# A change to a kernel

A Trainium2 kernel in raw Bass. Each change is traced through the code before it is run; then its result is given, and at the end why.

## The inputs

From the reference program:

~~~python
D_MODEL = 1024
BATCH = 1
SEQ = 512
DEPTH = 2
DEC_BATCH = 8
DEC_SEQ = 8
PAST_LEN = 512
PAGE_SIZE = 128
HEAD_DIM = 64
ML_HEADS = 4
RW_HEADS = 4
NSA_HEADS = 8
NSA_KV_HEADS = 2
NSA_GROUP = NSA_HEADS // NSA_KV_HEADS
ML_WIDTH = ML_HEADS * HEAD_DIM
RW_WIDTH = RW_HEADS * HEAD_DIM
NSA_WIDTH = NSA_HEADS * HEAD_DIM
KV_WIDTH = NSA_KV_HEADS * HEAD_DIM
MIX_WIDTH = ML_WIDTH + RW_WIDTH + NSA_WIDTH
ML_CHUNK = 64
ML_CONV = 4
ML_NORM_EPS = 1e-6
RW_LORA_W = 64
RW_LORA_A = 64
RW_LORA_G = 128
RW_GN_EPS = 64e-5
CMP_LEN = 32
CMP_STRIDE = 16
CMP_HID = 128
SEL_BLOCK = 64
SEL_TOPN = 8
WINDOW = 512
Q_BLOCK = 64
ROPE_THETA = 10000.0
D_FF = 2816
N_EXPERTS = 8
TOP_K = 2
D_EXP = 1408
RMS_EPS = 1e-6
NEG = -1e30
SEL_NEG = -1e9
FORCE_BONUS = 1e3
ML_COLS = 4 * ML_WIDTH + 2 * ML_HEADS
RW_COLS = 3 * RW_WIDTH + RW_LORA_W + RW_LORA_A + RW_LORA_G
NSA_COLS = NSA_WIDTH + 6 * KV_WIDTH + 3 * NSA_HEADS
N_IN = ML_COLS + RW_COLS + NSA_COLS
~~~

The reference program's inputs, by name, type and shape:

~~~text
x_prompt: float32 [1, 512, 1024]
x_sample: float32 [8, 8, 1024]
cache_nsa_kv: float32 [2, 40, 128, 4, 2, 64]
cache_win_kv: float32 [2, 8, 512, 2, 2, 64]
state_mlstm_C: float32 [2, 8, 4, 64, 64]
state_mlstm_n: float32 [2, 8, 4, 64]
state_mlstm_m: float32 [2, 8, 4]
state_mlstm_conv: float32 [2, 8, 3, 512]
state_rwkv_S: float32 [2, 8, 4, 64, 64]
state_rwkv_shift: float32 [2, 8, 1024]
page_table: int32 [8, 4]
norm_mix_w: float32 [2, 1024]
w_in: float32 [2, 1024, 3360]
ml_conv_w: float32 [2, 4, 512]
ml_conv_b: float32 [2, 512]
ml_b_i: float32 [2, 4]
ml_b_f: float32 [2, 4]
ml_norm_w: float32 [2, 256]
rw_mu: float32 [2, 1024]
rw_w0: float32 [2, 256]
rw_w2: float32 [2, 64, 256]
rw_a0: float32 [2, 256]
rw_a2: float32 [2, 64, 256]
rw_g2: float32 [2, 128, 256]
rw_k_k: float32 [2, 256]
rw_k_a: float32 [2, 256]
rw_r_k: float32 [2, 4, 64]
rw_ln_w: float32 [2, 256]
rw_ln_b: float32 [2, 256]
nsa_cmp_pos: float32 [2, 2, 32, 64]
nsa_cmp_w1: float32 [2, 2, 2048, 128]
nsa_cmp_w2: float32 [2, 2, 128, 64]
w_out: float32 [2, 1024, 1024]
norm_ffn_w: float32 [2, 1024]
ffn_w1: float32 [1, 1024, 2816]
ffn_w3: float32 [1, 1024, 2816]
ffn_w2: float32 [1, 2816, 1024]
moe_router: float32 [1, 1024, 8]
moe_w1: float32 [1, 8, 1024, 1408]
moe_w3: float32 [1, 8, 1024, 1408]
moe_w2: float32 [1, 8, 1408, 1024]
norm_final_w: float32 [1024]
~~~

## The kernel

This version passes the check below. Parts that the changes do not touch are left out, as marked.

~~~python
from contextlib import ExitStack
import numpy as np
import concourse.bass as bass
from concourse import mybir
F32 = mybir.dt.float32
F32R = mybir.dt.float32r
I32 = mybir.dt.int32
ALU = mybir.AluOpType
ACT = mybir.ActivationFunctionType
AX = mybir.AxisListType
P = 128
D = 1024
KD = D // P
SEQ = 512
NB = 8
TS = 8
NS_TOK = NB * TS
T = SEQ + NS_TOK
HALF = T // 2
PT = SEQ // P
TILES = [(i * P, P) for i in range(PT)] + [(SEQ, NS_TOK)]
DEPTH = 2
PAST = 512
PAGES = PAST // P
HD = 64
# ... lines 26 to 29 left out
FC = 11
NEG = -1e30
SCALE = HD ** -0.5
CQ, CK, CV, CO = 0, 2, 4, 6
CR, CWA, CRK, CRV, CG = 8, 10, 11, 13, 15
CNQ, CCK, CCV, CSK, CSV, CWK, CWV, CGATE = 16, 20, 21, 22, 23, 24, 25, 26
NCH = 27
# ... lines 37 to 121 left out
class Chain:
    def __init__(self, eng, sem):
        self.eng, self.sem, self.n = eng, sem, 0
    def __call__(self, ins, *signals):
# ... lines 126 to 128 left out
        for s in signals:
            self.eng.sem_inc(s, 1)
# ... lines 131 to 145 left out
def build(nc, A):
    with ExitStack() as ctx:
        sems = {}
        FIRST = ("mix_norm", "proj_", "w_in_", "conv_", "shift_", "f_", "exp_args", "m_rows", "rows_", "m_out", "ml_",
# ... lines 150 to 152 left out
        def S(name):
            if name not in sems:
                part = name.startswith(FIRST)
                if part or name.startswith(SECOND):
                    if used[part] == len(shared):
                        shared.append(ctx.enter_context(nc.semaphore(f"part_{len(shared)}")))
                    sems[name] = shared[used[part]]
                    used[part] += 1
                else:
                    sems[name] = ctx.enter_context(nc.semaphore(name))
            return sems[name]
# ... lines 164 to 176 left out
        cols_buf = put_at("cols_buf", NCH * T, place["cols"])
        small = put_at("small", 1400, place["small"])
        h_buf = put_at("h_buf", 5 * 2 * 256, place["h"])
        arena = put_at("arena", ARENA, place["arena"])
        page_buf = put_at("page_buf", NB * PAGES, place["page"], I32, 1)
        UNIT = FC * P
# ... lines 183 to 189 left out
        ps_buf = ctx.enter_context(nc.psum_tensor("ps_buf", [P, 8, 512], F32))
# ... lines 191 to 193 left out
        ident = tb("ident")
# ... lines 195 to 200 left out
        cols = cols_buf[:, :].rearrange("p (k t) -> p k t", t=T)
        HB = h_buf[:, :].rearrange("p (m i c) -> p m i c", m=2, i=5)
# ... lines 203 to 234 left out
        def bank(i, n=512, rows=P):
            return ps_buf[0:rows, i, 0:n]
        sync = nc.sync
# ... lines 238 to 244 stand in the diff
        rwpad = sp1.take(8, 1 + SEQ + NB * 9)
        def pad_p(pad, c, h, j, n=SEQ):
# ... lines 247 to 252 left out
        GT = sp2.take(5, P)
        qs = sp2.take(2, T)
        qmask = sp2.take(NB, NS_TOK)
        v1 = sp2.take(5, 260)
        wk = sp2.take(5, 256)
        DT = sp2.take(512)
        STb = sp2.take(512)
        Cp = sp2.take(260)
# ... lines 261 to 278 left out
        TK = tk_flat.rearrange("p (i c) -> p i c", i=5)
        XU = sp3.take(2, 256)
        S0 = sp3.take(256)
        mid = sp3.take(2, 4)
        RW_AT = (0, CR * T)
        M1 = [cols_buf[:, c:c + 1024].rearrange("p (h c) -> p h c", h=4) for c in RW_AT]
        M2 = [cols_buf[:, c + 1024:c + 2048].rearrange("p (h c) -> p h c", h=4) for c in RW_AT]
        Dm = [cols_buf[:, c + 2048:c + 2560] for c in RW_AT]
        Dt = [cols_buf[:, c + 2560:c + 3072] for c in RW_AT]
        S0s = sp3.take(2, NB, P)
        rmask = sp3.take(NB, 64)
# ... lines 290 to 294 left out
        def kr(j, i, which, n, lo=0, hi=P):
            o = 2 * TILES[i][0] + which * n
            return KR[lo:hi, j, o:o + n]
# ... lines 298 to 324 left out
        qrot = Space(cols_buf, 0, 4 * T).take(4, T)
        sp6 = Space(arena, 9 * UNIT, XL_AT)
# ... lines 327 to 333 left out
        htmp = Space(cols_buf, 2 * FC * T, NCH * T).take(2, T)
        def raw(slot, nk):
            return arena[:, slot * UNIT:slot * UNIT + nk * P]
# ... lines 337 to 346 stand in the diff
        def halves(v):
            return v.rearrange("p (a t) -> p a t", a=2)
# ... lines 349 to 353 left out
        def unit_products(slot, nk, size, xh, xl, b, before=None):
            wh = part(slot, 0, nk, size).rearrange("p (k c) -> p k c", c=P)
            wl = part(slot, 1, nk, size).rearrange("p (k c) -> p k c", c=P)
            for k in range(nk):
                if before:
                    before(k)
                for n_, (w, m) in enumerate(((wh, xh), (wh, xl), (wl, xh))):
                    f_, l_ = k == 0 and n_ == 0, k == nk - 1 and n_ == 2
# ... lines 362 to 364 left out
        def meet(eng, who):
            eng.drain().then_inc(S("phase_ended"), 1)
            meets[who] += 1
            eng.wait_ge(S("phase_ended"), 3 * meets[who])
        def norm_act(a, tag, rs, final=False):
            ac = nc.scalar
            for k in range(KD):
# ... lines 372 to 377 stand in the diff
                for k in range(KD):
                    ac.wait_ge(S(tag + "_scaled"), k + 1)
                    a(ac.copy(XH[:, k, :], ntmp[:, k % 3, :]), S(tag + "_hi"))
        def norm_pe(tag):
            for k in range(KD):
                nc.tensor.wait_ge(S(tag + "_squares"), k + 1)
                last = wide(6, tb("ones"), squares[:, k, :], k == 0, k == KD - 1)
# ... lines 385 to 400 left out
        def proj_sp(l):
            for c in range(NCH):
                if c >= 3:
                    sync.wait_ge(S("proj_split"), c - 2)
                sync.dma_start(raw(c % 3, KD), A["w_in"][l * NCH + c].rearrange("p k c -> p (k c)"))\
                    .then_inc(S(f"w_in_{c % 3}"), 16)
        def proj_hi(a, c):
# ... lines 408 to 418 stand in the diff
                if c >= 3:
                    nc.tensor.wait_ge(S("proj_out"), c - 2)
                b = 2 + 2 * (c % 3)
                unit_products(c % 2, KD, KD * P, XH, XL, b,
# ... lines 423 to 430 stand in the diff
                    proj_hi(a, c + 2)
# ... lines 432 to 434 left out
                if c < 4 or 8 <= c < 16:
                    pad, k, h = (qkpad, c, 3) if c < 4 else (rwpad, c - 8, 1)
                    a(nc.scalar.copy(pad[:, k, h:h + HALF], bank(b, HALF)))
                    a(nc.scalar.copy(pad[:, k, h + HALF:h + SEQ], bank(b + 1, rest)))
                    a(nc.scalar.copy(pad_s(pad, k, h, h), s64), S("proj_out"))
# ... lines 440 to 443 left out
                else:
                    a(nc.scalar.copy(halves(cols[:, c, :]), two(b)), S("proj_out"))
# ... lines 446 to 488 left out
        def rows_dve(v):
# ... lines 490 to 521 left out
            v(ve.tensor_tensor(til(RT), G[0:4, 0:SEQ].rearrange("p (c t) -> p c t", t=P),
                               seg12[0:4, 0, 0:4].unsqueeze(2).to_broadcast([4, 4, P]), ALU.add))
            v(ve.tensor_tensor(seg(RT), G[0:4, SEQ:T].rearrange("p (b t) -> p b t", t=TS),
                               seg12[0:4, 0, 4:12].unsqueeze(2).to_broadcast([4, NB, TS]), ALU.add), S("exp_args"))
            v(ve.tensor_copy(seg12[0:4, 2, 0:4], R[0:4, RM, P - 1:SEQ:P]))
            v(ve.tensor_copy(seg12[0:4, 2, 4:12], R[0:4, RM, SEQ + TS - 1:T:TS]), S("m_out"))
        def rows_act(a):
            ac = nc.scalar
            ac.wait_ge(S("rows_start"), 1)
            a(ac.activation(G[96:120, :], cols[64:88, CGATE, :], ACT.Sigmoid))
            ac.wait_ge(S("f_abs"), 1)
# ... lines 533 to 562 stand in the diff
                    last = pe.matmul(o, ident[0:n, 0:n], mask, start=False, stop=True)
                last.then_inc(S("ml_logd"), 1)
                for h in range(4):
                    j, f = h // 2, h % 2
                    last = pe.matmul(ps_buf[0:n, 1 + f, j * n:j * n + n], cols[64 * f:64 * f + 64, CK + j, t0:t0 + n],
                                     cols[64 * f:64 * f + 64, CQ + j, t0:t0 + n], start=True, stop=True)
# ... lines 569 to 572 left out
                else:
                    pe.wait_ge(S("ml_state"), i + 1)
                for j in range(2):
                    o = ps_buf[0:n, 3, j * 130:j * 130 + 130]
                    if i < 4:
                        pe.matmul(o, qs[:, j, t0:t0 + n], Cp[:, j * 130:j * 130 + 130], start=True, stop=False)
# ... lines 579 to 585 left out
                    for f in range(2):
                        last = pe.matmul(ps_buf[0:n, 3, j * 130 + 65 * f:j * 130 + 65 * f + 65],
                                         STb[0:n, (2 * f + j) * n:(2 * f + j) * n + n],
                                         v1[0:n, i, (2 * j + f) * 65:(2 * j + f) * 65 + 65], start=False, stop=f == 1)
                last.then_inc(S("ml_num"), 1)
                if i < 4:
                    for j in range(2):
                        last = pe.matmul(ps_buf[:, 4, j * 130:j * 130 + 130], wk[:, i, 128 * j:128 * j + 128],
                                         v1[:, i, 130 * j:130 * j + 130], start=True, stop=True)
                    last.then_inc(S("ml_add"), 1)
                else:
                    for j in range(2):
                        pe.wait_ge(S("ml_vm"), j + 1)
                        for g in range(3):
                            nb = min(3, NB - 3 * g)
                            last = pe.matmul(ps_buf[:, 4 + g, 0:nb * 130], wk[0:64, 4, 128 * j:128 * j + 128],
                                             vm[0:64, 3 * g:3 * g + nb, :], start=True, stop=True)
                        last.then_inc(S("ml_add"), 1)
        def ml_act(a):
# ... lines 605 to 611 stand in the diff
                                    bias=GT[0:n, i, h:h + 1]))
                ac.sem_inc(S("ml_D"), 1)
                if i < 4:
# ... lines 615 to 623 stand in the diff
            v(ve.tensor_copy(gates[:, 0:4, :], GT[:, 0:4, 96:120]))
            ve.wait_ge(S("ml_spread"), 1)
# ... lines 626 to 639 stand in the diff
                ve.wait_ge(S("ml_kq"), i + 1)
                ve.wait_ge(S("ml_D"), i + 1)
# ... lines 642 to 644 left out
                if i == 4:
                    ve.wait_ge(S("ml_qmask_used"), 1)
                    v(ve.tensor_tensor(qmask, qs[:, 1, SEQ:T].unsqueeze(1).to_broadcast([P, NB, NS_TOK]),
# ... lines 648 to 652 left out
                v(ve.tensor_tensor(den[0:n, 0:4], den[0:n, 0:4], GT[0:n, i, 64:68], ALU.max))
                v(ve.reciprocal(den[0:n, 4:8], den[0:n, 0:4]))
                v(ve.tensor_tensor(HB[0:n, 0, i, :].rearrange("p (h d) -> p h d", h=4), num[:, :, 0:HD],
                                   den[0:n, 4:8].unsqueeze(2).to_broadcast([n, 4, HD]), ALU.mult))
# ... lines 657 to 663 left out
                else:
# ... lines 665 to 673 left out
                    ve.sem_inc(S("ml_final"), 1)
        def rwprep_pe():
# ... lines 676 to 698 left out
            for i, (t0, n) in enumerate(TILES):
                if i >= 2:
                    pe.wait_ge(S("rw_rows_out"), i - 1)
# ... lines 702 to 707 left out
        def rwprep_act(a):
# ... lines 709 to 714 left out
            ac.sem_inc(S("rw_kk_len"), 1)
# ... lines 716 to 727 left out
            ac.sem_inc(S("rw_g_out"), 1)
# ... lines 729 to 736 left out
        def rwprep_dve(v):
# ... lines 738 to 766 left out
            ve.sem_inc(S("rw_cum"), 1)
# ... lines 768 to 792 left out
            for i, (t0, n) in enumerate(TILES):
                ve.wait_ge(S("rw_rows"), i + 1)
                b = 6 - 2 * (i % 2)
                v(ve.tensor_copy(TK[0:n, i, 0:512], ps_buf[0:n, b, 0:512]))
                v(ve.tensor_copy(TK[0:n, i, 512:768], ps_buf[0:n, b + 1, 0:256]), S("rw_rows_out"))
# ... lines 798 to 800 left out
        def rw_pe():
            pe = nc.tensor
            rounds = [0, 0]
# ... lines 804 to 811 stand in the diff
                            lo, hi = 64 * f, 64 * f + 64
                            last = pe.matmul(ps_buf[0:n, 4 * s_ + b + f, j * 2 * n:(j + 1) * 2 * n], m[lo:hi, j, t0:t0 + n],
                                             KR[lo:hi, j, 2 * t0:2 * t0 + 2 * n], start=True, stop=True)
                        last.then_inc(S(sig), 1)
                for s_, i in enumerate(group):
                    n = TILES[i][1]
                    pe.wait_ge(S("rw_D1"), i + 1)
                    for q in range(4):
                        last = pe.transpose(ps_buf[0:n, 4 * s_, q * n:q * n + n], Dt[s_][0:n, q * n:q * n + n], ident[0:n, 0:n])
                    last.then_inc(S("rw_D1T"), 1)
                n, L = TILES[group[0]][1], levels(group[0])
                for k in range(1, L):
                    for s_ in range(len(group)):
                        rounds[s_] += 1
                        pe.wait_ge(S(f"rw_level_{s_}"), rounds[s_])
                        for q in range(4):
                            last = pe.matmul(ps_buf[0:n, 4 * s_, q * n:q * n + n], M1[s_][0:n, q, 0:n],
# ... lines 829 to 841 left out
        def rw_tile_pe(i, s_):
            pe = nc.tensor
            t0, n = TILES[i]
            pe.wait_ge(S("rw_inv"), i + 1)
            if i < 4:
                pe.wait_ge(S("rw_state"), i + 1)
            else:
                pe.wait_ge(S("rw_state_in"), 16)
            for j in range(2):
                o = ps_buf[0:n, 3, P * j:P * j + P]
                if i < 4:
                    pe.matmul(o, kr(j, i, 0, n), S0[:, P * j:P * j + P], start=True, stop=False)
                else:
                    pe.wait_ge(S("rw_kmask"), j + 1)
                    for b in range(NB):
                        last = pe.matmul(o, kmask[:, b, :], S0s[:, j, b, :], start=b == 0, stop=False)
                    last.then_inc(S("rw_kmask_used"), 1)
                for f in range(2):
                    c = P * j + 64 * f
# ... lines 861 to 866 stand in the diff
                last = pe.matmul(ps_buf[0:n, 3, 256 + 64 * h:256 + 64 * h + 64], Dt[s_][0:n, q * n:q * n + n],
                                 XU[0:n, 0, 64 * h:64 * h + 64], start=True, stop=True)
            last.then_inc(S("rw_U"), 1)
# ... lines 870 to 894 stand in the diff
                    pe.wait_ge(S("rw_umask"), j + 1)
                    for g in range(2):
                        o = ps_buf[:, 2 * j + g, 0:512]
                        pe.matmul(o, TK[0:n, i, P * j:P * j + P], umask[0:n, 4 * g:4 * g + 4, :], start=True, stop=False)
# ... lines 899 to 904 stand in the diff
            rounds = [0, 0]
            for group in RW_GROUPS:
                n, L = TILES[group[0]][1], levels(group[0])
                mask = tb("rwp" if n == P else "rws", n)[:, 0:2 * n].unsqueeze(1).to_broadcast([n, 2, 2 * n])
                def lev(k):
                    return tb("lev", n)[:, P * k:P * k + n].unsqueeze(1).to_broadcast([n, 4, n])
# ... lines 911 to 916 left out
                for s_, i in enumerate(group):
                    ve.wait_ge(S("rw_prods"), i + 1)
                    masked(M1, s_, 0)
                    v(ve.tensor_tensor(q4(Dt[s_]), M1[s_][0:n, :, 0:n], lev(0), ALU.mult))
# ... lines 921 to 948 left out
                ve.sem_inc(S("rw_inv"), 1)
                if pair:
                    grow(2, Dt, 1, S("rw_inv"))
                for i in group:
                    rw_tile_dve(v, i)
        def rw_tile_dve(v, i):
            ve = nc.vector
            t0, n = TILES[i]
            def spread(dst, j, which, sig):
                v(ve.tensor_tensor(dst, kr(j, 4, which, 64).unsqueeze(1).to_broadcast([P, NB, 64]),
                                   tb("segbt").rearrange("p (b t) -> p b t", b=NB), ALU.mult), S(sig))
            if i == 4:
                spread(kmask, 0, 0, "rw_kmask")
                spread(rmask, 0, 1, "rw_rmask")
                ve.wait_ge(S("rw_kmask_used"), 1)
# ... lines 964 to 982 stand in the diff
                        ve.wait_ge(S("rw_add"), 1)
                    for m, src in ((umask, XU[0:64, 1, P * j:P * j + P]), (vmask, TK[0:64, 4, 512 + P * j:512 + P * j + P])):
                        v(ve.tensor_tensor(m[0:64], src.unsqueeze(1).to_broadcast([64, NB, P]),
                                           tb("segsb", 64).unsqueeze(2).to_broadcast([64, NB, P]), ALU.mult))
                    ve.sem_inc(S("rw_umask"), 1)
                ve.wait_ge(S("rw_add"), 2)
                for j in range(2):
                    for g in range(2):
                        w = S0s[:, j, 4 * g:4 * g + 4, :]
                        v(ve.tensor_tensor(w, w, ps_buf[:, 2 * j + g, 0:512].rearrange("p (b c) -> p b c", b=4), ALU.add))
                    v(ve.tensor_tensor(S0s[:, j], S0s[:, j], prod[:, j, 4:12].unsqueeze(2).to_broadcast([P, NB, P]), ALU.mult))
                ve.sem_inc(S("rw_final"), 1)
        def head_norm_var(v, m):
            ve = nc.vector
            hb = h_buf[:, 1280 * m:1280 * m + 1280].rearrange("p (g d) -> p g d", d=HD)
# ... lines 998 to 1000 left out
            v(ve.tensor_tensor(hb, hb, mean.unsqueeze(2).to_broadcast([P, 20, HD]), ALU.subtract))
# ... lines 1002 to 1004 left out
        def head_norm_scale(v, m):
            ve = nc.vector
            hb = h_buf[:, 1280 * m:1280 * m + 1280].rearrange("p (g d) -> p g d", d=HD)
            var = n64b[:, 20 * m:20 * m + 20]
            ve.wait_ge(S("hn_root"), m + 1)
            v(ve.reciprocal(var, var))
# ... lines 1011 to 1016 stand in the diff
                for j in range(2):
# ... lines 1018 to 1030 left out
            a(nc.scalar.activation(var, var, ACT.Sqrt), S("hn_root"))
        def hn_pe():
# ... lines 1033 to 1038 stand in the diff
                        o = ps_buf[:, b, t0:t0 + n] if i < 4 else ps_buf[:, b + 1, 0:n]
                        last = pe.transpose(o, HB[0:n, m, i, P * j:P * j + P], ident[0:n, 0:n])
                    last.then_inc(S("hn_T"), 1)
        ROPED = [(CNQ, 0), (CNQ + 1, 1), (CNQ + 2, 2), (CNQ + 3, 3), (CSK, None), (CWK, None)]
        def cmp_pe():
            pe = nc.tensor
            for r_, (c, _) in enumerate(ROPED):
# ... lines 1046 to 1050 left out
            for w, c in enumerate((CSV, CWV)):
                for i, (t0, n) in enumerate(TILES):
                    o = ps_buf[0:n, 2 * w, i * P:i * P + P] if i < 4 else ps_buf[0:n, 2 * w + 1, 0:P]
                    last = pe.transpose(o, cols[:, c, t0:t0 + n], ident)
# ... lines 1055 to 1083 left out
        def cmp_act(a):
# ... lines 1085 to 1093 left out
            ac.sem_inc(S("at_vrows_out"), 1)
# ... lines 1095 to 1102 left out
        def cmp_dve(v):
# ... lines 1104 to 1117 left out
            for j in range(2):
# ... lines 1119 to 1122 left out
                ve.sem_inc(S("cmp_in"), 1)
# ... lines 1124 to 1151 left out
        def at_pe():
            pe = nc.tensor
            def scores(u):
                i, br, g, h = UNITS[u]
                t0, n, b = P * i, width(u), u % 3
# ... lines 1157 to 1230 left out
        def at_dve(v):
            ve = nc.vector
            for s_ in range(NU + 5):
# ... lines 1234 to 1257 left out
                if ends_branch(s_ - 4):
# ... lines 1259 to 1264 left out
                    for g in range(2):
                        dst = oacc[:, i, :, 64 * g:64 * g + 64]
                        src = ps_buf[:, 5 + br, 256 * g:256 * g + 256].rearrange("p (h d) -> p h d", h=4)
# ... lines 1268 to 1273 left out
                    ve.sem_inc(S("at_acc"), 1)
# ... lines 1275 to 1280 left out
        def sa_pe():
# ... lines 1282 to 1299 left out
            def turn(u):
# ... lines 1301 to 1305 left out
                pe.transpose(ps_buf[0:64, 5, 0:P], Sb[:, u % 3, SEQ:T], ident).then_inc(S("sa_T"), 1)
# ... lines 1307 to 1377 left out
        def sa_dve(v):
# ... lines 1379 to 1423 left out
            for g in range(2):
                v(ve.tensor_tensor(osamp[:, :, 64 * g:64 * g + 64],
                                   ps_buf[:, 7, 128 * g:128 * g + 128].rearrange("p (q d) -> p q d", q=2),
                                   sgate[:, :, g, 0].unsqueeze(2).to_broadcast([P, 2, HD]), ALU.mult))
# ... lines 1428 to 1440 left out
            for q in range(2):
# ... lines 1442 to 1453 stand in the diff
                    nc.scalar.wait_ge(S("wo_x"), k - 1)
                a(nc.scalar.copy(split_v[:, k % 2, :], hmix[:, k, :]), S("wo_x_hi"))
                if k < 3:
                    wo_hi(a, k)
# ... lines 1458 to 1471 stand in the diff
                if c >= 3:
                    nc.tensor.wait_ge(S("wo_out"), c - 2)
                b = 2 * (c % 3)
                unit_products(c % 3, KD, UNIT, XH, XL, b,
# ... lines 1476 to 1544 left out
        def nk_of(u):
            return KD if u < 2 * FC else FC
        def ex_sp(e):
            for u in range(NUN):
                sync.wait_ge(S("g_raw_free"), e * NUN + (u + 1))
                src = A["w13"][e * 2 * FC + u] if u < 2 * FC else A["w2"][e * KD + (u - 2 * FC)]
                sync.dma_start(raw(u % 3, nk_of(u)), src).then_inc(S(f"g_raw_in_{u % 3}"), 16)
        def ex_act(a, e):
            ac = nc.scalar
# ... lines 1554 to 1560 stand in the diff
                    ac.wait_ge(S("g_h"), e * FC + (f + 1))
                    a(ac.activation(halves(sg[:, f % 2, :]), two(0), ACT.Silu), S("g_silu"))
# ... lines 1563 to 1569 stand in the diff
                pe.wait_ge(S("g_w_ready"), e * NUN + (u + 1))
                if u < 2 * FC:
# ... lines 1572 to 1576 left out
                    unit_products(u % 3, KD, UNIT, XH, XL, 2 * w)\
# ... lines 1578 to 1608 left out
        def iteration_ends(eng, tag):
            eng.drain().then_inc(S(tag + "_arrived"), 1)
            eng.wait_ge(S(tag + "_go"), 1)
            eng.sem_inc(S(tag + "_left"), 1)
        def clear(tag):
# ... lines 1614 to 1627 left out
            sync.sem_inc(S(tag + "_go"), 1)
# ... lines 1629 to 1642 left out
        with nc.Block() as block:
            @block.vector
            def _(eng):
# ... lines 1646 to 1649 left out
                eng.sem_inc(S("g_out_free"), FREE_OUT)
                eng.sem_inc(S("g_h"), 2)
                with eng.Fori(0, DEPTH) as l:
# ... lines 1653 to 1674 left out
                    meet(eng, "dve")
# ... lines 1676 to 1681 left out
            def _(eng):
                a = Chain(eng, S("act_chain"))
                eng.wait_ge(S("g_in"), 80)
                with eng.Fori(0, DEPTH) as l:
                    eng.wait_ge(S("small_in"), 48)
                    norm_act(a, "mix_norm", rstd)
                    proj_act(a)
                    meet(eng, "act")
                    rows_act(a)
# ... lines 1691 to 1696 stand in the diff
                    meet(eng, "act")
                    at_act(a)
                    meet(eng, "act")
                    sa_act(a)
                    meet(eng, "act")
# ... lines 1702 to 1708 stand in the diff
                    iteration_ends(eng, "layer")
                norm_act(Chain(eng, S("g_chain_act")), "g_fin", rstd, final=True)
            @block.gpsimd
            def _(eng):
# ... lines 1713 to 1718 stand in the diff
                        ex_pool(Chain(eng, S("g_chain_ex_pool")), e + 2 * l)
                        eng.sem_clear(S("g_chain_ex_pool"))
                    iteration_ends(eng, "layer")
            @block.tensor
            def _(eng):
                eng.wait_ge(S("g_in"), 80)
                eng.sem_inc(S("g_unit_done"), FREE_PARTS)
                with eng.Fori(0, DEPTH) as l:
                    norm_pe("mix_norm")
                    proj_pe()
                    meet(eng, "pe")
                    ml_pe()
                    meet(eng, "pe")
# ... lines 1732 to 1750 left out
            def _(eng):
                eng.dma_start(tab[:, :], A["tab"]).then_inc(S("g_in"), 16)
                eng.dma_start(x, A["x"]).then_inc(S("g_in"), 16)
                eng.dma_start(router, A["router"]).then_inc(S("g_in"), 16)
                eng.dma_start(nfin, A["nfin"]).then_inc(S("g_in"), 16)
                eng.dma_start(page_buf[:, :], A["pages"]).then_inc(S("g_in"), 16)
                eng.sem_inc(S("g_raw_free"), FREE_RAW)
                with eng.Fori(0, DEPTH) as l:
                    one = lambda name, k: A[name][bass.ds(k, 1)]
                    def ld(dst, name, k, sem):
                        eng.dma_start(dst, A[name][k]).then_inc(S(sem), 16)
# ... lines 1762 to 1767 left out
                    eng.dma_start(A["o_state"][l], state_out).then_inc(S("state_outs"), 16)
                    eng.wait_ge(S("phase_ended"), 3)
# ... lines 1770 to 1772 left out
                    eng.dma_start(A["o_m"][l], seg12[0:4, 2, :]).then_inc(S("ml_outs"), 16)
                    eng.wait_ge(S("ml_final"), 1)
                    eng.dma_start(A["o_Cp"][l], Cp).then_inc(S("ml_outs"), 16)
                    eng.dma_start(A["o_Cs"][l], Cs.rearrange("p j b c -> p (j b c)")).then_inc(S("ml_outs"), 16)
                    eng.wait_ge(S("phase_ended"), 6)
# ... lines 1778 to 1786 left out
                    eng.dma_start(A["o_Sp"][l], S0).then_inc(S("rw_outs"), 16)
                    eng.dma_start(A["o_Ss"][l], S0s.rearrange("p j b c -> p (j b c)")).then_inc(S("rw_outs"), 16)
# ... lines 1789 to 1793 left out
                    eng.dma_start(A["o_kv"][l], cols[:, CCK:CCK + 4, :]).then_inc(S("kv_outs"), 16)
                    eng.dma_start(A["o_wkv"][l], cols[:, CWK:CWK + 2, :]).then_inc(S("kv_outs"), 16)
                    eng.wait_ge(S("phase_ended"), 9)
                    for q in range(2):
                        for b in range(4):
                            w = l * NB + 4 * q + b
                            eng.dma_start(wkq[q][:, b, :], A["win_k"][w]).then_inc(S(f"qwin_{q}"), 16)
                            eng.dma_start(wvq[q][:, b, :, :], A["win_v"][w].rearrange("(c p) d -> p c d", p=P))\
                                .then_inc(S(f"qwin_{q}"), 16)
                    for b in range(NB):
                        for c in range(PAGES):
                            k = b * PAGES + c
                            pg = eng.value_load(page_buf[0:1, k:k + 1], min_val=0, max_val=POOL - 1)
                            eng.dma_start(skq[b // 4][:, b % 4, P * c:P * c + P],
# ... lines 1808 to 1814 stand in the diff
                    with eng.Fori(0, experts(l)) as e:
                        ex_sp(e + 2 * l)
                    clear("layer")
                for k in range(KD):
                    eng.wait_ge(S("g_fin_done"), k + 1)
                    eng.dma_start(A["o_y"][k], hmix[:, k, :]).then_inc(S("g_y"), 16)
# ... lines 1821 to 1851 left out
    cols = np.array(in_columns())
# ... lines 1853 to 1922 left out
def unpack(r):
# ... lines 1924 to 1931 left out
    Cp = r["o_Cp"].reshape(DEPTH, P, 2, 1, 130)
# ... lines 1933 to 1955 left out
def kernel(**inputs):
# ... lines 1957 to 1960 left out
    A = {}
    for name, a in arrays.items():
        A[name] = nc.dram_tensor("d_" + name, a.shape, mybir.dt.from_np(a.dtype), kind="ExternalInput").ap()
    for name, shape in OUTS.items():
        A[name] = nc.dram_tensor("d_" + name, shape, F32, kind="ExternalOutput").ap()
# ... lines 1966 to 1968 left out
~~~

## The check

Each version is built for the chip and then run in the instruction-level simulator with its race detector on. The run must end, and the outputs must be finite and agree with the reference within bounds. A version can fail by a data race, a semaphore race, a deadlock, NaN or inf, wrong values, a read of memory that it has not written, or a refusal by the build. The simulator fills memory that was never written with NaN and refuses most reads of bytes that still belong to an earlier tile. The race detector takes semaphore waits and drains, with what follows from them, as order. Queue order serves between TensorE's matmuls and transposes, except in the row-tile case below; on another engine it does not order a compute instruction's write after an earlier compute instruction's read, whatever the distance. It also counts as data races, when nothing orders them, two engines on one PSUM bank and 32-partition quadrant, reads included; two matmuls from different row tiles of one tiling mode into one bank and quadrant; and two Pool instructions in which different Q7 cores both read or both write the same 16 partitions, the cores being counted from each operand's start partition. A wait on an engine's compute instruction covers its earlier compute instructions. Most reads of SBUF or PSUM bytes last written under another tensor's name are refused, padding included.

## Change 1, to the kernel above

~~~diff
--- before.py
+++ after.py
@@ -238,7 +238,7 @@
         hsp = Space(h_buf, 0, 2560)
         rstd = hsp.take(T)
         ntmp = hsp.take(3, T)
-        squares = cols_buf[:, 0:KD * T].rearrange("p (k t) -> p k t", t=T)
+        squares = cols_buf[:, 4 * T:(4 + KD) * T].rearrange("p (k t) -> p k t", t=T)
         split_v = split_buf[:, :].rearrange("p (k t) -> p k t", t=T)
         sp1 = Space(arena, 3 * UNIT + 2 * 2 * KD * P, XL_AT)
         qkpad = sp1.take(4, 3 + SEQ + NB * 11)
@@ -337,10 +337,10 @@
         def part(slot, which, nk, size=UNIT):
             a = (2 * slot + which) * size
             return whl_buf[:, a:a + nk * P]
-        def split_hi(a, slot, rslot, nk, size, *sig):
-            a(nc.scalar.copy(part(slot, 0, nk, size), raw(rslot, nk)), *sig)
-        def split_lo(g, slot, rslot, nk, size, *sig):
-            g(nc.gpsimd.tensor_tensor(part(slot, 1, nk, size), raw(rslot, nk), part(slot, 0, nk, size).bitcast(F32),
+        def split_hi(a, slot, src, nk, size, *sig):
+            a(nc.scalar.copy(part(slot, 0, nk, size), src), *sig)
+        def split_lo(g, slot, src, nk, size, *sig):
+            g(nc.gpsimd.tensor_tensor(part(slot, 1, nk, size), src, part(slot, 0, nk, size).bitcast(F32),
                                       ALU.subtract), *sig)
         def two(b, rows=P):
             return ps_buf[0:rows, b:b + 2, 0:HALF]
@@ -372,6 +372,9 @@
                 if tag == "ffn_norm":
                     ac.wait_ge(S("wo_out"), k + 1)
                 a(ac.activation(squares[:, k, :], x[:, k, :], ACT.Square), S(tag + "_squares"))
+            if tag == "mix_norm":
+                for c in range(2):
+                    proj_hi(a, c)
             ac.wait_ge(S(tag + "_mean"), 1)
             a(ac.activation(rs, rs, ACT.Sqrt), S(tag + "_root"))
             if not final:
@@ -408,11 +411,11 @@
             nc.scalar.wait_ge(S(f"w_in_{c % 3}"), 16 * (c // 3 + 1))
             if c >= 2:
                 nc.scalar.wait_ge(S("proj_done"), c - 1)
-            split_hi(a, c % 2, c % 3, KD, KD * P, S("proj_hi"))
+            split_hi(a, c % 2, raw(c % 3, KD), KD, KD * P, S("proj_hi"))
         def proj_pool(g):
             for c in range(NCH):
                 nc.gpsimd.wait_ge(S("proj_hi"), c + 1)
-                split_lo(g, c % 2, c % 3, KD, KD * P, S("proj_split"))
+                split_lo(g, c % 2, raw(c % 3, KD), KD, KD * P, S("proj_split"))
         def proj_pe():
             for c in range(NCH):
                 nc.tensor.wait_ge(S("proj_split"), c + 1)
@@ -423,8 +426,6 @@
                               (lambda k: nc.tensor.wait_ge(S("mix_norm_done"), k + 1)) if c == 0 else None)\
                     .then_inc(S("proj_done"), 1)
         def proj_act(a):
-            for c in range(2):
-                proj_hi(a, c)
             for c in range(NCH):
                 nc.scalar.wait_ge(S("proj_done"), c + 1)
                 if c + 2 < NCH:
@@ -533,30 +534,42 @@
             a(ac.activation(R[0:4, RL, :], R[0:4, RT, :], ACT.Exp, scale=-1.0), S("f_exp"))
             ac.wait_ge(S("f_one"), 1)
             a(ac.activation(R[0:4, RL, :], R[0:4, RL, :], ACT.Ln), S("f_ln"))
+            ac.wait_ge(S("ml_clear"), 1)
+            for i, (t0, n) in enumerate(TILES):
+                ac.wait_ge(S("ml_kv"), i + 1)
+                a(ac.copy(wk[0:n, i, :], ps_buf[0:n, KV_BANK[i], 0:256]))
+                a(ac.copy(v1[0:n, i, :].rearrange("p (h d) -> p h d", h=4)[:, :, 0:HD],
+                          ps_buf[0:n, KV_BANK[i], 256:512].rearrange("p (h d) -> p h d", h=4)), S("ml_kv_out"))
             ac.wait_ge(S("exp_args"), 1)
             a(ac.activation(G[64:68, :], R[0:4, RM, :], ACT.Exp, scale=-1.0))
             a(ac.activation(R[0:4, RI, :], R[0:4, RI, :], ACT.Exp))
             a(ac.activation(seg12[0:4, 1, :], seg12[0:4, 1, :], ACT.Exp))
             a(ac.activation(G[32:36, :], R[0:4, RT, :], ACT.Exp), S("rows_done"))
+        KV_BANK = (2, 3, 4, 5, 7)
+        def ml_pool(g):
+            nc.gpsimd.wait_ge(S("phase_ended"), 3)
+            g(nc.gpsimd.memset(v1, 1.0))
+            g(nc.gpsimd.memset(Cp, 0.0))
+            g(nc.gpsimd.memset(h_buf[:, :], 0.0), S("ml_clear"))
         def ml_pe():
             pe = nc.tensor
+            for i, (t0, n) in enumerate(TILES):
+                for c in range(4):
+                    last = pe.transpose(ps_buf[0:n, KV_BANK[i], c * P:c * P + P], cols[:, CK + c, t0:t0 + n], ident)
+                last.then_inc(S("ml_kv"), 1)
             pe.wait_ge(S("rows_done"), 1)
             for i, (t0, n) in enumerate(TILES):
                 last = pe.transpose(ps_buf[0:n, i // 4, (i % 4) * P:(i % 4) * P + P], G[:, t0:t0 + n], ident)
             last.then_inc(S("ml_cols"), 1)
+            pe.wait_ge(S("ml_kv_out"), 5)
             for j in range(2):
                 wide(2 + 2 * j, pairsel(j), R[0:4, RI, :])
                 last = pe.matmul(ps_buf[:, 6, 12 * j:12 * j + 12], pairsel(j), seg12[0:4, 1, :], start=True, stop=True)
             last.then_inc(S("ml_spread"), 1)
             for i, (t0, n) in enumerate(TILES):
-                pe.wait_ge(S("ml_spread_out") if i == 0 else S("ml_kv_out"), 1 if i == 0 else i)
-                for c in range(4):
-                    last = pe.transpose(ps_buf[0:n, 7, c * P:c * P + P], cols[:, CK + c, t0:t0 + n], ident)
-                last.then_inc(S("ml_kv"), 1)
-            for i, (t0, n) in enumerate(TILES):
                 mask = tb("mlp" if n == P else "mls", n)[:, 0:n]
                 if i == 0:
-                    pe.wait_ge(S("ml_kv_out"), 5)
+                    pe.wait_ge(S("ml_spread_out"), 1)
                 for h in range(4):
                     o = ps_buf[0:n, 0, h * n:h * n + n]
                     pe.matmul(o, onehot(h, n), R[0:4, RU, t0:t0 + n], start=True, stop=False)
@@ -605,7 +618,7 @@
             ac = nc.scalar
             for i, (t0, n) in enumerate(TILES):
                 ac.wait_ge(S("ml_logd"), i + 1)
-                ac.wait_ge(S("ml_kv_out"), 5)
+                ac.wait_ge(S("ml_spread_out"), 1)
                 for h in range(4):
                     idx = (h % 2) * 2 + h // 2
                     a(ac.activation(DT[0:n, idx * n:idx * n + n], ps_buf[0:n, 0, h * n:h * n + n], ACT.Exp,
@@ -615,9 +628,8 @@
                     ac.wait_ge(S("ml_S"), i + 1)
         def ml_dve(v):
             ve = nc.vector
-            v(ve.memset(Cp, 0.0))
-            v(ve.memset(v1, 1.0))
-            v(ve.memset(h_buf[:, :], 0.0), S("ml_state"))
+            ve.wait_ge(S("ml_clear"), 1)
+            ve.sem_inc(S("ml_state"), 1)
             ve.wait_ge(S("ml_cols"), 1)
             v(ve.tensor_copy(GT[:, 0:4, :], bank(0).rearrange("p (i c) -> p i c", c=P)))
             v(ve.tensor_copy(GT[0:64, 4, :], ps_buf[0:64, 1, 0:P]))
@@ -626,14 +638,10 @@
             for j in range(2):
                 v(ve.tensor_tensor(halves(qs[:, j, :]), halves(cols[:, CQ + j, :]), two(2 + 2 * j), ALU.mult))
             v(ve.tensor_copy(decb, ps_buf[:, 6, 0:24].rearrange("p (j c) -> p j c", j=2)), S("ml_spread_out"))
+            ve.wait_ge(S("ml_kv_out"), 5)
             for i, (t0, n) in enumerate(TILES):
-                ve.wait_ge(S("ml_kv"), i + 1)
-                v(ve.tensor_tensor(wk[0:n, i, :].rearrange("p (h d) -> p h d", h=4),
-                                   ps_buf[0:n, 7, 0:256].rearrange("p (h d) -> p h d", h=4),
-                                   GT[0:n, i, 32:36].unsqueeze(2).to_broadcast([n, 4, HD]), ALU.mult))
-                v(ve.tensor_copy(v1[0:n, i, :].rearrange("p (h d) -> p h d", h=4)[:, :, 0:HD],
-                                 ps_buf[0:n, 7, 256:512].rearrange("p (h d) -> p h d", h=4)), S("ml_kv_out"))
-            for i, (t0, n) in enumerate(TILES):
+                rows_k = wk[0:n, i, :].rearrange("p (h d) -> p h d", h=4)
+                v(ve.tensor_tensor(rows_k, rows_k, GT[0:n, i, 32:36].unsqueeze(2).to_broadcast([n, 4, HD]), ALU.mult))
                 if i == 4:
                     v(ve.tensor_tensor(qmask, qs[:, 0, SEQ:T].unsqueeze(1).to_broadcast([P, NB, NS_TOK]),
                                        tb("segbt").rearrange("p (b t) -> p b t", b=NB), ALU.mult), S("ml_qmask"))
@@ -804,8 +812,11 @@
             for group in RW_GROUPS:
                 for s_, i in enumerate(group):
                     t0, n = TILES[i]
-                    if s_:
-                        pe.wait_ge(S("rw_tile" if group[0] else "rw_rows_out"), group[0] or len(TILES))
+                    if s_ and group[0]:
+                        pe.wait_ge(S("rw_tile"), group[0])
+                        pe.wait_ge(S("rw_state"), group[0] + 1)
+                    if s_ and not group[0]:
+                        pe.wait_ge(S("rw_rows_out"), len(TILES))
                     for b, m, sig in ((0, nbt, "rw_prods"), (2, kht, "rw_prods2")):
                         for h in range(4):
                             j, f = h // 2, h % 2
@@ -861,6 +872,25 @@
                     last = pe.matmul(ps_buf[0:n, 3, c:c + 64], M2[s_][0:n, 2 * f + j, 0:n], TK[0:n, i, 512 + c:512 + c + 64],
                                      start=False, stop=f == 1)
             last.then_inc(S("rw_X"), 1)
+            pe.wait_ge(S("rw_inv"), i + 1 if s_ or i == 4 else i + 2)
+            if i:
+                pe.wait_ge(S("rw_tile"), i)
+            for j in range(2):
+                o = ps_buf[0:n, 4 + j, 0:P]
+                if i < 4:
+                    pe.matmul(o, kr(j, i, 1, n), S0[:, P * j:P * j + P], start=True, stop=False)
+                else:
+                    pe.wait_ge(S("rw_rmask"), j + 1)
+                    for b in range(NB):
+                        last = pe.matmul(o, rmask[:, b, :], S0s[:, j, b, :], start=b == 0, stop=False)
+                    last.then_inc(S("rw_rmask_used"), 1)
+                for f in range(2):
+                    c = P * j + 64 * f
+                    pe.matmul(ps_buf[0:n, 4 + j, 64 * f:64 * f + 64], M2[s_][0:n, 2 * f + j, n:2 * n],
+                              TK[0:n, i, 512 + c:512 + c + 64], start=False, stop=False)
+                if i < 4:
+                    pe.matmul(ps_buf[:, 6 + j, 0:P], TK[0:n, i, 256 + P * j:256 + P * j + P],
+                              TK[0:n, i, 512 + P * j:512 + P * j + P], start=True, stop=False)
             pe.wait_ge(S("rw_X_out"), i + 1)
             for h in range(4):
                 q = (h % 2) * 2 + h // 2
@@ -870,25 +900,14 @@
             pe.wait_ge(S("rw_U_out"), i + 1)
             if i < 4:
                 for j in range(2):
-                    o = ps_buf[:, 7, 256 + P * j:256 + P * j + P]
-                    pe.matmul(o, TK[0:n, i, P * j:P * j + P], XU[0:n, 1, P * j:P * j + P], start=True, stop=False)
-                    pe.matmul(o, TK[0:n, i, 256 + P * j:256 + P * j + P], TK[0:n, i, 512 + P * j:512 + P * j + P],
-                              start=False, stop=True)
-            for j in range(2):
-                o = ps_buf[0:n, 7, P * j:P * j + P]
-                if i < 4:
-                    pe.matmul(o, kr(j, i, 1, n), S0[:, P * j:P * j + P], start=True, stop=False)
-                else:
-                    pe.wait_ge(S("rw_rmask"), j + 1)
-                    for b in range(NB):
-                        last = pe.matmul(o, rmask[:, b, :], S0s[:, j, b, :], start=b == 0, stop=False)
-                    last.then_inc(S("rw_rmask_used"), 1)
+                    last = pe.matmul(ps_buf[:, 6 + j, 0:P], TK[0:n, i, P * j:P * j + P],
+                                     XU[0:n, 1, P * j:P * j + P], start=False, stop=True)
+                last.then_inc(S("rw_state_add"), 1)
+            for j in range(2):
                 for f in range(2):
                     c = P * j + 64 * f
-                    pe.matmul(ps_buf[0:n, 7, c:c + 64], M1[s_][0:n, 2 * f + j, n:2 * n], XU[0:n, 1, c:c + 64],
-                              start=False, stop=False)
-                    last = pe.matmul(ps_buf[0:n, 7, c:c + 64], M2[s_][0:n, 2 * f + j, n:2 * n],
-                                     TK[0:n, i, 512 + c:512 + c + 64], start=False, stop=f == 1)
+                    last = pe.matmul(ps_buf[0:n, 4 + j, 64 * f:64 * f + 64], M1[s_][0:n, 2 * f + j, n:2 * n], XU[0:n, 1, c:c + 64],
+                                     start=False, stop=f == 1)
             last.then_inc(S("rw_y"), 1)
             if i == 4:
                 for j in range(2):
@@ -899,6 +918,10 @@
                         last = pe.matmul(o, TK[0:n, i, 256 + P * j:256 + P * j + P], vmask[0:n, 4 * g:4 * g + 4, :],
                                          start=False, stop=True)
                     last.then_inc(S("rw_add"), 1)
+        def rw_act(a):
+            for i, (t0, n) in enumerate(TILES):
+                nc.scalar.wait_ge(S("rw_y"), i + 1)
+                a(nc.scalar.copy(HB[0:n, 1, i, :].rearrange("p (j c) -> p j c", j=2), ps_buf[0:n, 4:6, 0:P]), S("rw_tile"))
         def rw_dve(v):
             ve = nc.vector
             v(ve.memset(S0, 0.0), S("rw_state"))
@@ -964,19 +987,21 @@
                 spread(kmask, 1, 0, "rw_kmask")
             ve.wait_ge(S("rw_X"), i + 1)
             v(ve.tensor_copy(XU[0:n, 0, :], ps_buf[0:n, 3, 0:256]), S("rw_X_out"))
-            ve.wait_ge(S("rw_U"), i + 1)
-            v(ve.tensor_copy(XU[0:n, 1, :], ps_buf[0:n, 3, 256:512]), S("rw_U_out"))
             if i == 4:
                 ve.wait_ge(S("rw_rmask_used"), 1)
                 spread(rmask, 1, 1, "rw_rmask")
-            ve.wait_ge(S("rw_y"), i + 1)
+            ve.wait_ge(S("rw_U"), i + 1)
+            v(ve.tensor_copy(XU[0:n, 1, :], ps_buf[0:n, 3, 256:512]), S("rw_U_out"))
             if i < 4:
-                v(ve.tensor_tensor(S0, S0, ps_buf[:, 7, 256:512], ALU.add))
+                ve.wait_ge(S("rw_state_add"), i + 1)
+                v(ve.tensor_tensor(S0.rearrange("p (j c) -> p j c", j=2), S0.rearrange("p (j c) -> p j c", j=2),
+                                   ps_buf[:, 6:8, 0:P], ALU.add))
                 for j in range(2):
                     w = S0[:, P * j:P * j + P]
                     v(ve.scalar_tensor_tensor(w, w, ups[:, j, i:i + 1], tb("onesbd"), ALU.mult, ALU.mult),
                       *([S("rw_state")] if j else []))
-            v(ve.tensor_copy(HB[0:n, 1, i, :], ps_buf[0:n, 7, 0:256]), S("rw_tile"))
+            else:
+                ve.wait_ge(S("rw_y"), 5)
             if i == 4:
                 for j in range(2):
                     if j:
@@ -1011,6 +1036,7 @@
             v(ve.tensor_tensor(hb, hb, var.unsqueeze(2).to_broadcast([P, 20, HD]), ALU.mult), S("hn_done"))
         def hn_dve(v):
             ve = nc.vector
+            ve.wait_ge(S("rw_tile"), len(TILES))
             head_norm_var(v, 1)
             head_norm_scale(v, 1)
             for m in range(2):
@@ -1033,6 +1059,7 @@
             pe = nc.tensor
             for m in range(2):
                 pe.wait_ge(S("hn_done"), m + 1)
+                pe.wait_ge(S("rw_tile"), len(TILES))
                 for j in range(2):
                     for i, (t0, n) in enumerate(TILES):
                         b = 2 * (2 * (1 - m) + j)
@@ -1442,12 +1469,14 @@
                 for h in range(4):
                     v(ve.tensor_copy(hmix[:, 4 + h, SEQ + 32 * q:SEQ + 32 * q + 32].rearrange("p (b t) -> p b t", t=TS),
                                      ps_buf[:, 6, P * q:P * q + P].rearrange("p (b i t) -> p b i t", i=4, t=TS)[:, :, h, :]))
+        def wo_raw(slot):
+            return cols_buf[:, slot * KD * P:(slot + 1) * KD * P]
         def wo_sp(l):
             for c in range(KD):
-                if c >= 3:
-                    sync.wait_ge(S("wo_split"), c - 2)
-                sync.dma_start(raw(c % 3, KD), A["w_out"][l * KD + c].rearrange("p k c -> p (k c)"))\
-                    .then_inc(S(f"w_out_{c % 3}"), 16)
+                if c >= 2:
+                    sync.wait_ge(S("wo_split"), c - 1)
+                sync.dma_start(wo_raw(c % 2), A["w_out"][l * KD + c].rearrange("p k c -> p (k c)"))\
+                    .then_inc(S(f"w_out_{c % 2}"), 16)
         def wo_act(a):
             for k in range(KD):
                 if k >= 2:
@@ -1458,14 +1487,14 @@
             for c in range(3, KD):
                 wo_hi(a, c)
         def wo_hi(a, c):
-            nc.scalar.wait_ge(S(f"w_out_{c % 3}"), 16 * (c // 3 + 1))
+            nc.scalar.wait_ge(S(f"w_out_{c % 2}"), 16 * (c // 2 + 1))
             if c >= 3:
                 nc.scalar.wait_ge(S("wo_done"), c - 2)
-            split_hi(a, c % 3, c % 3, KD, UNIT, S("wo_hi"))
+            split_hi(a, c % 3, wo_raw(c % 2), KD, UNIT, S("wo_hi"))
         def wo_pool(g):
             for c in range(KD):
                 nc.gpsimd.wait_ge(S("wo_hi"), c + 1)
-                split_lo(g, c % 3, c % 3, KD, UNIT, S("wo_split"))
+                split_lo(g, c % 3, wo_raw(c % 2), KD, UNIT, S("wo_split"))
         def wo_pe():
             for c in range(KD):
                 nc.tensor.wait_ge(S("wo_split"), c + 1)
@@ -1554,7 +1583,7 @@
             for u in range(NUN):
                 ac.wait_ge(S(f"g_raw_in_{u % 3}"), e * (16 * NUN // 3) + 16 * (u // 3 + 1))
                 ac.wait_ge(S("g_unit_done"), e * NUN + (u + 1))
-                split_hi(a, u % 3, u % 3, nk_of(u), UNIT, S("g_w_hi"))
+                split_hi(a, u % 3, raw(u % 3, nk_of(u)), nk_of(u), UNIT, S("g_w_hi"))
                 if u >= 3 and u % 2 == 1 and (u - 3) // 2 < FC:
                     f = (u - 3) // 2
                     ac.wait_ge(S("g_unit_done"), e * NUN + (2 * f + 1 + FREE_PARTS))
@@ -1563,7 +1592,7 @@
         def ex_pool(g, e):
             for u in range(NUN):
                 nc.gpsimd.wait_ge(S("g_w_hi"), e * NUN + (u + 1))
-                split_lo(g, u % 3, u % 3, nk_of(u), UNIT, S("g_w_ready"), S("g_raw_free"))
+                split_lo(g, u % 3, raw(u % 3, nk_of(u)), nk_of(u), UNIT, S("g_w_ready"), S("g_raw_free"))
         def ex_pe(e):
             pe = nc.tensor
             for u in range(NUN):
@@ -1691,6 +1720,7 @@
                     ml_act(a)
                     meet(eng, "act")
                     rwprep_act(a)
+                    rw_act(a)
                     hn_act(a, 1)
                     iteration_ends(eng, "half")
                     cmp_act(a)
@@ -1702,7 +1732,7 @@
                     wo_act(a)
                     norm_act(a, "ffn_norm", rstd)
                     rt_act(a)
-                    meet(eng, "act")
+                    eng.drain().then_inc(S("phase_ended"), 1)
                     with eng.Fori(0, experts(l)) as e:
                         ex_act(Chain(eng, S("g_chain_ex_act")), e + 2 * l)
                         eng.sem_clear(S("g_chain_ex_act"))
@@ -1713,6 +1743,7 @@
                 g = Chain(eng, S("pool_chain"))
                 with eng.Fori(0, DEPTH) as l:
                     proj_pool(g)
+                    ml_pool(g)
                     iteration_ends(eng, "half")
                     wo_pool(g)
                     with eng.Fori(0, experts(l)) as e:
@@ -1808,7 +1839,7 @@
                                           A["pages_k"][l * POOL + pg]).then_inc(S(f"qpages_{b}"), 16)
                             eng.dma_start(svq[b // 4][:, b % 4, c, :],
                                           A["pages_v"][l * POOL + pg]).then_inc(S(f"qpages_{b}"), 16)
-                    eng.wait_ge(S("phase_ended"), 15)
+                    eng.wait_ge(S("phase_ended"), 12)
                     wo_sp(l)
                     eng.wait_ge(S("state_outs"), 16)
                     eng.wait_ge(S("wo_split"), KD)
~~~

### Trace

1. Hunks in order.
- `squares` moves from columns 0:8T to 4T:12T of `cols_buf` (T=576, so 2304:6912).
- `split_hi` and `split_lo` take a source AP.
- `proj_hi(a, 0)` and `proj_hi(a, 1)` move from `proj_act` into `norm_act("mix_norm")`.
- `rows_act` copies transposed K and V to `wk` and `v1` from banks 2,3,4,5,7.
- `ml_pool` sets `v1` to 1.0, clears `Cp` and `h_buf` and signals `ml_clear`.
- `ml_pe` transposes K/V first. `ml_act` and tile 0 of `ml_pe` wait on `ml_spread_out`. `ml_dve` scales `wk` in place.
- `rw_pe`: the slot-1 products of group (2,3) wait on `rw_tile` and `rw_state`.
- `rw_tile_pe`: y goes to banks 4,5 and the state to banks 6,7, with `rw_state_add`. `rw_act` evacuates y and owns `rw_tile`. `hn_dve` and `hn_pe` wait on it.
- `wo` weights go to `cols_buf` 0:2048 in two slots, with loads from `phase_ended` 12.
- ACT's last meet becomes an increment only.

2. Early `proj_hi`. Can ACT block before the mean? It waits `w_in_0`, then `w_in_1`, at 16. `proj_sp` has no wait for c<3. The two writes go to parts 0 and 1, and c<2 needs no `proj_done`. In layer 2, ACT passed `iteration_ends(eng, "layer")`, so the expert matmuls are over. The pool split of c=0 touches nothing of the norm. The final norm has tag `g_fin` and skips the hunk.

3. Pool clears. `wait_ge(S("phase_ended"), 3)` comes after all three engines drained the norm and projection, so `rstd` and `ntmp` in `h_buf` are dead. The memsets start on the same partitions, so each Q7 core keeps its own 16. SBUF operands suit Pool. ACT waits `ml_clear` before writing `v1`, and DVE waits it before raising `ml_state`, so PE reads a cleared `Cp`. Whether `rows_dve` has scratch in these buffers is in lines left out.

4. K/V transposes. Four blocks of 128 fill exactly one 512-word bank. Tile 0 uses bank 2, tile 1 bank 3, tile 4 bank 7 with rows 0:64. `proj_out` readers ended by phase 3. ACT copies bank 2 while PE writes bank 3, which is no collision. The G transposes use banks 0,1. The spread writes banks 2..5 only after `pe.wait_ge(S("ml_kv_out"), 5)`. A cycle? PE waits `rows_done`, ACT waits `exp_args`, and DVE needs `f_exp` and `f_ln`, both signalled earlier. None.

5. Removed waits in ml. ACT used `ml_kv_out` 5 as its proof that `GT` was written. That semaphore is now ACT's own, but `ml_spread_out` comes after both `GT` copies and the `qs` products. PE likewise leaves banks 0..6 to DVE until that signal before tile 0 reuses 0 and 1.

6. `wk` is written twice, by ACT and then by DVE. Is the scaled value there when PE forms `ml_add`? DVE scales tile i at the head of its body, before it makes `STb` for tile i. PE's num matmul reads `STb` ahead of the add matmul. The wait on `STb` is in lines left out, but its producer is later on DVE's chain. Tile 4 is also covered by `ml_vm`. `wk` rows 64:128 of tile 4 are never read: both uses take 0:64.

7. rw, tile 0 (s_=0). PE issues X into bank 3, then waits `rw_inv` 2. Slot 1 owned banks 4..7 until its inverse: `grow(2, Dt, 1, S("rw_inv"))` gives the second count before `rw_tile_dve(v, 0)`. DVE does not need tile 0 for it. The slot-1 rounds on PE in the printed loop over k precede the tile calls; the rest is left out. M2 of slot 1 must be masked out of banks 6,7 before tile 1 may use it, which is also by `rw_inv` 2.

8. Tile 1: `rw_inv` 2, `rw_tile` 1 (ACT read banks 4,5), and `rw_state` 2 (DVE read banks 6,7 of tile 0). Group (2,3): slot-1 products wait `rw_tile` 2 and `rw_state` 3. The memset gives 1, tiles 0 and 1 give 2 and 3, so both pairs of banks are free. Tile 2 waits `rw_inv` 4 and tile 3 waits 4. Tile 4 waits `rw_inv` 5 and `rw_tile` 4.

9. Accumulation. Each of banks 4..7 holds one group: y opens with `start=True` over 0:P, and M2 and M1 follow with start False. The Trainium skill (PSUM) says a `first_mm` matmul clears the bits of the whole bank on its quadrants; the U matmuls use bank 3 only, so open sums in banks 4..7 keep their bits.

10. DVE no longer waits `rw_y` for i<4. What does PE still read at that time? M1 of tile 1 in the y matmuls. The next DVE write of M1 follows `rw_prods` 3, whose matmuls are issued after those y matmuls. A wait on an engine's compute instruction covers its earlier compute instructions, so it is ordered. S0: the y read of S0 is ahead of `rw_state_add`. XU[:,1] of the next tile is written after `rw_U` i+2, later again. M2's readers are likewise ahead.

11. Tile 4. DVE spreads kmask 0 and rmask 0, then kmask 1 after its use. PE raises `rw_X` 5, uses rmask 0, and waits `rw_rmask` 2. DVE copies X, meets `rw_rmask_used` 1, and spreads rmask 1. PE continues, so there is no cycle. `umask` follows `rw_y` 5; its matmuls use banks 0..3, apart from ACT's 4,5.

12. `hn_pe` with m=0 writes banks 4..7 and now waits `rw_tile` 5, so ACT has left banks 4,5. DVE's last read of 6,7 precedes its tile 4 signals. `hn_dve` waits the same count before it reads HB of m=1. The wait in front of the `o_Sp` DMA is left out.

13. `wo` loads. c=2 into slot 0 waits `wo_split` 1; c=7 waits 6. The semaphores reach 64 each, and c=7 asks 16*(3+1)=64. ACT at k=2 waits `w_out_0` 32; that needs only Pool's first split, which needs `wo_hi` 1, already given. The slots end at 2048, and `squares` begins at 2304, so ffn squares do not meet a late w_out read.

14. The same slots lie under `qrot`, columns 0:2304, and SP now writes them at `phase_ended` 12, while sa runs. at's readers are drained. Does sa read `qrot[..., SEQ:T]` directly (columns 512:576, 1088:1152, 1664:1728)? The sa operands are in lines left out. The printed output layout `(b i t)` of 128 rows suggests a packed query copy, but when it is made is not shown. This stays open.

15. ACT's last meet. ACT still adds its count, so DVE and PE reach 18. ACT may start splitting expert weights early, into `whl_buf` parts. Their last readers are the wo matmuls, and `norm_act("ffn_norm")` waited `wo_out` up to 8. `two(0)` is read only after `g_unit_done` from PE, which sits behind its meet. SP fills `raw` after `wo_split` KD, which follows ACT's meet at 15.

16. Weighing. Every printed bank, slot and count closes. The riskiest new access is the w_out load over `qrot` during sa; the printed line that orders it after at is `eng.wait_ge(S("phase_ended"), 12)`, and no printed sa line reads `qrot`. Next is the y/state use of banks 4..7, closed by `pe.wait_ge(S("rw_inv"), i + 1 if s_ or i == 4 else i + 2)`. The forecast is a pass, with a data race in sa as the main alternative.

Verdict before the run: it passes the check (chance of passing: 68 in 100).

### Result

The version passed the check.

## Why change 1 passed

A near version failed with a data race:

~~~text
PsumBankConflict: PSUM bank conflict (core 0): PE WRITE(ps_buf) and the earlier Activation READ(ps_buf) both use PSUM bank 4, partitions 0-31, and nothing orders them: the earlier instruction is Activation instruction #160 and engine PE is only synchronized with Activation instructions through #159.
Prior Instruction I-3256 : ACT TensorCopy wait:S[part_72]>=5 out=[dt.float32@h_buf_54_set+2304:[[2560, 64], [1, 256]]] in=[dt.float32@ps_buf_set+2048:[[4096, 64], [512, 2], [1, 128]]]  update:S[act_chain]++1
[cut]
~~~

From that version to this one:

~~~diff
--- before.py
+++ after.py
@@ -1060,4 +1060,5 @@
             for m in range(2):
                 pe.wait_ge(S("hn_done"), m + 1)
+                pe.wait_ge(S("rw_tile"), len(TILES))
                 for j in range(2):
                     for i, (t0, n) in enumerate(TILES):
~~~

The easiest place to break is the hand-over of banks 4 and 5 at the end of the rw phase. The change moves the y evacuation to ACT: `rw_act` copies `ps_buf[0:n, 4:6, 0:P]` and signals `rw_tile`. `hn_pe` then starts with m=0, where `b = 2 * (2 * (1 - m) + j)` gives bank 4 first. Its other wait, `hn_done` 1, is likely raised by the m=0 normalisation and does not follow ACT's tile 4 copy.

The near version lacks only `pe.wait_ge(S("rw_tile"), len(TILES))` in `hn_pe`. Its message names the ACT read: wait at 5, 64 partitions, banks 4 and 5, output at h_buf+2304 = 1280 + 4*256, so tile 4 of m=1. PE knew ACT only through #159, which fits `pe.wait_ge(S("rw_tile"), i)` with i=4; the read is #160. The message does not name the PE instruction; it is likely the first `hn_pe` transpose. The added wait for 5 covers #160.

Before the change, DVE copied bank 7 into HB and raised `rw_umask` afterwards, and PE waited for that count.

The deciding rule, two engines on one bank and quadrant without order, is in the message and in the Trainium skill's PSUM page, which reports `PSUM_COLLISION` for such overlaps on trn2. The near version was not run on a chip.

The trace in hindsight. Step 12 decided it: banks 4..7 for m=0, `rw_tile` 5, ACT out of 4 and 5. Step 10 gives `rw_prods` 3 for the M1 writes; for tile 1's own slot, slot 1, the count before the write is 4, so the order holds with more room. Step 16 ranks the `w_out` load over `qrot` as riskiest, while the near run failed at the place of step 12. Steps 3, 4, 6, 7, 12 and 14 rest partly on left-out lines: scratch use in `rows_dve`, the `f_ln` order, the `STb` wait, the PE rounds, the wait before the `o_Sp` DMA, and the sa operands. Step 10 also assumes where the tile calls stand. The pass settles these for the checker only, step 14's `qrot` doubt included.

To carry over. When the evacuation of a PSUM bank moves to another engine, check each later phase's first write to that bank for a wait on the new reader's last copy, since a wait that covered the old reader need not cover the new one.
